# A change to a kernel

A Trainium2 kernel in Tile. Each change is traced through the code before it is run; then its result is given, and at the end why.

## The inputs

From the reference program:

~~~python
D_MODEL = 1024
BATCH = 1
SEQ = 128
DEPTH = 1
DEC_BATCH = 1
DEC_SEQ = 512
PAST_LEN = 128
GRID_W = 64
MLA_HEADS = 8
QK_NOPE = 128
QK_ROPE = 64
V_HEAD = 128
Q_LORA = 256
KV_LORA = 256
ROPE_BASE = 10000.0
ATTN_BLOCK = 128
SSD_HEADS = 16
SSD_HEADDIM = 64
SSD_INNER = SSD_HEADS * SSD_HEADDIM
SSD_GROUPS = 4
SSD_STATE = 64
SSD_CONV = 3
SSD_CHUNK = 128
SSD_CONV_DIM = SSD_INNER + 2 * SSD_GROUPS * SSD_STATE
D_FF = 2816
FFN_CONV = 3
EPS = 1e-6
IN_SPLITS = (Q_LORA, KV_LORA, QK_ROPE, SSD_INNER, SSD_INNER, SSD_GROUPS * SSD_STATE,
             SSD_GROUPS * SSD_STATE, 2 * SSD_HEADS, D_MODEL, D_MODEL)
IN_COLS = Q_LORA + KV_LORA + QK_ROPE + 2 * SSD_INNER + 2 * SSD_GROUPS * SSD_STATE + 2 * SSD_HEADS + 2 * D_MODEL
kernel_name = "hybrid_mla_ssd_convffn_diffusion_step"
~~~

The reference program's inputs, by name, type and shape:

~~~text
x_prompt: float32 [1, 128, 1024]
x_sample: float32 [1, 512, 1024]
c: float32 [1, 1024]
cache_ckv: float32 [1, 1, 128, 256]
cache_krope: float32 [1, 1, 128, 64]
state_ssd: float32 [1, 1, 2, 16, 64, 64]
c_ctx: float32 [1024]
w_ada: float32 [1, 1024, 6144]
b_ada: float32 [1, 6144]
norm_attn_g: float32 [1, 1024]
w_in: float32 [1, 1024, 5216]
q_norm_g: float32 [1, 256]
kv_norm_g: float32 [1, 256]
w_uq: float32 [1, 256, 1536]
w_ukv: float32 [1, 256, 2048]
w_o_mla: float32 [1, 1024, 1024]
ssd_conv_w: float32 [1, 3, 1536]
ssd_conv_b: float32 [1, 1536]
ssd_dt_bias: float32 [1, 2, 16]
ssd_A_log: float32 [1, 2, 16]
ssd_D: float32 [1, 16]
ssd_norm_g: float32 [1, 1024]
w_o_ssd: float32 [1, 1024, 1024]
w_out: float32 [1, 1024, 1024]
norm_ffn_g: float32 [1, 1024]
w_up: float32 [1, 1024, 5632]
ffn_conv_w: float32 [1, 3, 5632]
ffn_conv_b: float32 [1, 5632]
w_down: float32 [1, 2816, 1024]
final_norm_g: float32 [1024]
~~~

## The kernel

This version passes the check below. Parts that the changes do not touch are left out, as marked.

~~~python
import math
from contextlib import ExitStack
import numpy as np
import concourse.bass as bass
import concourse.tile as tile
from concourse import mybir
from concourse._compat import with_exitstack
F32 = mybir.dt.float32
F32R = mybir.dt.float32r
AF = mybir.ActivationFunctionType
ALU = mybir.AluOpType
AX = mybir.AxisListType
D = 1024
NP = 128
NS = 512
T = NP + NS
CTX = 128
KD = D // 128
H = 8
HP = H // 2
SH = 16
NG = 4
NC = T // 128
DFF = 2816
NF = DFF // 128
HALF = 384
GRID_W = 64
EPS = 1e-6
RAW = 4
WARM = 40
WARM2 = 8
NR1 = 4
SCALE = 1.0 / math.sqrt(192)
L0 = 512 - HALF
V_GATT, V_GFFN, V_GFIN, V_BADA = 0, 8, 16, 24
V_GQ, V_GKV, V_GSSD, V_DSSD = 72, 74, 76, 84
V_CW, V_CB = 92, 128
V_FW, V_FB = 140, 272
V_DTB, V_ALOG, V_EPS, V_END = 316, 348, 380, 381
@with_exitstack
def trunk_kernel(ctx: ExitStack, tc: tile.TileContext, a: dict):
    nc = tc.nc
    PE, ACT, DVE, POOL = nc.tensor, nc.scalar, nc.vector, nc.gpsimd
    cp = ctx.enter_context(tc.tile_pool(name="cp", bufs=1))
    ws = ctx.enter_context(tc.tile_pool(name="ws", bufs=2))
    pg = ctx.enter_context(tc.tile_pool(name="pg", bufs=21))
    pp = ctx.enter_context(tc.tile_pool(name="pp", bufs=2, space=bass.MemoryType.PSUM))
    uid = [0]
    def nm(s):
        uid[0] += 1
        return f"{s}{uid[0]}"
    def page(dt=F32, pool=None):
        return (pool or pg).tile([128, T], dt, tag="pgr", name=nm("pg"))
    def stage():
        return pg.tile([128, T], F32, tag="stg", name=nm("st"), bufs=2)
    def big():
        return pp.tile([128, 1024], F32, tag="big", name=nm("big"), bufs=2)
    def small():
        return pp.tile([128, 512], F32, tag="sm", name=nm("sm"), bufs=4)
    def f(x):
        return x.bitcast(F32)
    def sub(eng, out, x, hi):
        eng.tensor_tensor(out, x, f(hi), ALU.subtract)
    def split(hi, lo, src, eng=None):
        ACT.copy(hi, src)
        sub(eng or DVE, lo, src, hi)
    wn = [0]
    def wpair(pool=None, bufs=2):
        p = pool or ws
        return (
            p.tile([128, 1024], F32R, tag="whi", name=nm("whi"), bufs=bufs),
            p.tile([128, 1024], F32R, tag="wlo", name=nm("wlo"), bufs=bufs),
        )
    def wload(src, n, eng=None, pair=None):
        raw = ws.tile([128, 1024], F32, tag="raw", name=nm("raw"), bufs=RAW)
        nc.sync.dma_start(raw[:, :n], src)
        hi, lo = pair or wpair()
        split(hi[:, :n], lo[:, :n], raw[:, :n], eng or POOL)
        return hi, lo
    def mm3(outs, hi, lo, rhs, first, last):
        plan = [(hi, rhs[0]), (hi, rhs[1]), (lo, rhs[0])]
        for i, (w, r) in enumerate(plan):
            for o, s in outs:
                PE.matmul(o, w, r[:, s], start=first and i == 0, stop=last and i == 2)
    def halves(ps):
        return [(ps[:, L0:512], slice(0, HALF)), (ps[:, 512 : 512 + T - HALF], slice(HALF, T))]
    def mid(ps):
        return ps[:, L0 : L0 + T]
    GROUPS = ((0, slice(0, NP)), (1, slice(NP, T)))
    cv = cp.tile([128, KD, 2], F32)
    nc.scalar.dma_start(cv, a["cvec"])
    vec = cp.tile([128, V_END], F32)
    cons = cp.tile([128, 6 * 128], F32)
    ident, ones, le, ge, gt, lt = (cons[:, i * 128 : (i + 1) * 128] for i in range(6))
    gtr = cp.tile([128, 128], F32R)
    ltr = cp.tile([128, 128], F32R)
    eps = vec[:, V_EPS : V_EPS + 1]
    mod = cp.tile([128, 48, 2], F32)
    a1 = cp.tile([128, 8, 2], F32)
    a2 = cp.tile([128, 8, 2], F32)
    def sumsq(sqs, c):
        ps = small()
        for i in range((c.stop - c.start) // 128):
            o = c.start + i * 128
            for n, sq in enumerate(sqs):
                PE.matmul(ps[:, i : i + 1], sq[:, o : o + 128], ones[:, 0:1], start=n == 0, stop=n == len(sqs) - 1)
        return ps
    def rstd_cols(ps, n, nt):
        st = ws.tile([128, 8], F32, tag="rst", name=nm("rst"), bufs=2)[:, 0:nt]
        ACT.activation(st, ps[:, 0:nt], AF.Sqrt, bias=eps, scale=1.0 / n)
        DVE.reciprocal(st, st)
        return st
    def diag(dg, st):
        for i in range(st.shape[1]):
            DVE.tensor_scalar(dg[:, i * 128 : (i + 1) * 128], ident, st[:, i : i + 1], None, ALU.mult)
    def rstd_rows(ps, n, c):
        w = c.stop - c.start
        dg = ws.tile([128, HALF], F32, tag="dg", name=nm("dg"), bufs=1)[:, 0:w]
        diag(dg, rstd_cols(ps, n, w // 128))
        rp = small()[:, 0:w]
        PE.matmul(rp, ones, dg, start=True, stop=True)
        return rp
    dummy = cp.tile([128, 1], F32)
    def sqrt_table(x):
        ACT.activation(dummy, x[:, 0:1], AF.Sqrt)
    PARTS = (slice(0, HALF), slice(HALF, T))
    def rstd_full(sq, n, out, dg):
        st = rstd_cols(sumsq([sq], slice(0, T)), n, NC)
        diag(dg, st)
        for c in PARTS:
            rp = small()[:, 0 : c.stop - c.start]
            PE.matmul(rp, ones, dg[:, c], start=True, stop=True)
            ACT.copy(out[:, c], rp)
    def add_sq(acc, x, sq):
        ACT.activation(sq, x, AF.Square)
        if acc is not None:
            POOL.tensor_tensor(sq, sq, acc, ALU.add)
        return sq
    def ada_mm(js, raws=None):
        n = len(js)
        ps = small()
        for i, j in enumerate(js):
            raw = raws[i] if raws else ws.tile([128, 1024], F32, tag="raw", name=nm("raw"), bufs=RAW)
            nc.sync.dma_start(raw, a["w_ada"][j])
            for s in range(2):
                for g in range(4):
                    k = 2 * g + s
                    PE.matmul(
                        ps[32 * g : 32 * g + 32, i * 128 : (i + 1) * 128],
                        cs[:, k, :],
# ... lines 151 to 155 left out
        sb = raw[:, 0 : n * 128]
        ACT.copy(sb, ps[:, 0 : n * 128])
        return ps, sb
    def ada_sum(js, ps, sb):
        n = len(js)
        pt = ps[:, 256 : 256 + n * 128]
        for i in range(n):
            c = slice(i * 128, (i + 1) * 128)
            PE.transpose(pt[:, c], sb[:, c], ident)
        st = ws.tile([128, 2, 2], F32, tag="adast", name=nm("adast"), bufs=2)
        DVE.tensor_reduce(st[:, 0:n, :], pt.rearrange("p (i g r) -> p i r g", g=4, r=32)[:, :, 0:2, :], AX.X, ALU.add)
        for i, j in enumerate(js):
            DVE.tensor_scalar(mod[:, j, :], st[:, i, :], vec[:, V_BADA + j : V_BADA + j + 1], None, ALU.add)
    def ada_rows(tiles, tile, nraw):
        crow = []
        for r in range(2):
            t = tile("crow", 2)
            nc.sync.dma_start(t, a["crow"][r : r + 1, :].to_broadcast([128, D]))
            ACT.activation(t, t, AF.Silu)
            crow.append(t)
        left = list(tiles)
        def step(after):
            j = left.pop(0)
            raw = tile("araw", nraw)
            nc.sync.dma_start(raw, a["w_adar"][j - 16])
            with tc.issue_after(after.ins):
                for r in range(2):
                    out = raw if r else tile("junk", 1)
                    DVE.scalar_tensor_tensor(out, raw, 1.0, crow[r], ALU.mult, ALU.mult, accum_out=mod[:, j, r : r + 1])
                DVE.tensor_scalar(mod[:, j, :], mod[:, j, :], vec[:, V_BADA + j : V_BADA + j + 1], None, ALU.add)
        return step
    def scale_col(out, sc, g):
        DVE.tensor_scalar(out, sc, 1.0, vec[:, g : g + 1], ALU.add, ALU.mult)
    def modulate(xn, acol, sh, hi, lo, eng):
        for r, s in GROUPS:
            DVE.tensor_scalar(xn[:, s], xn[:, s], acol[:, r : r + 1], sh[:, r : r + 1], ALU.mult, ALU.add)
        ACT.copy(hi, xn)
        sub(eng, lo, xn, hi)
    xn = []
    sqp = ctx.enter_context(ExitStack())
    tmp = sqp.enter_context(tc.tile_pool(name="tmp", bufs=3))
    warm = tmp.tile([128, 512], F32R, name="warm", bufs=1)
    wps = small()
    def warm_up(n):
        for _ in range(n):
            PE.matmul(wps, warm[:, 0:128], warm, start=True, stop=True)
    def ada_h(k):
        js = (8 + k, k)
        parts[k] = (js, *ada_mm(js, [tmp.tile([128, 1024], F32, tag="araw", name=nm("araw"), bufs=8) for _ in range(2)]))
    def ada_col(k):
        ada_sum(*parts.pop(k))
        scale_col(a1[:, k, :], mod[:, 8 + k, :], V_GATT + k)
    def norm_x(k):
        (POOL if k in (3, 5) else DVE).tensor_tensor(xn[k], xn[k], r, ALU.mult)
    def make_h(k):
        hi, lo = page(F32R), page(F32R)
        modulate(xn[k], a1[:, k, :], mod[:, k, :], hi, lo, POOL if k in (1, 3, 5) else DVE)
        hT.append((hi, lo))
    def first_raw(src, n):
        raw = ws.tile([128, 1024], F32, tag="raw", name=nm("raw"), bufs=RAW)[:, 0:n]
        nc.sync.dma_start(raw, src)
        return [t[:, 0:n] for t in wpair(tmp, 3)] + [raw]
    def first_split(w):
        split(w[0], w[1], w[2], POOL)
    parts = {}
    hT = []
    kv = [page(), page()]
    krdt = cp.tile([128, T], F32)
    cs = cp.tile([128, KD, 32], F32)
    r = tmp.tile([128, T], F32, tag="r", name="r0", bufs=2)
    dg = tmp.tile([128, T], F32, tag="r", name="dg0", bufs=2)
    with tc.manual_schedule(engines={PE.engine, ACT.engine, DVE.engine, nc.sync.engine}):
# ... lines 228 to 232 left out
        warm_up(WARM)
        for k in range(KD):
            t = page()
            nc.sync.dma_start(t, a["xT"][k])
            xn.append(t)
        nc.sync.dma_start(vec, a["vecs"])
        nc.sync.dma_start(cons, a["consts"])
        sqs = []
        for k in range(KD):
            sq = tmp.tile([128, T], F32, tag="sq", name=nm("sq"), bufs=5)
            ACT.activation(sq, xn[k], AF.Square)
            sqs.append(sq)
            if k == 3:
                POOL.tensor_tensor(sq, sq, sqs[2], ALU.add)
            elif k != 2 and k:
                DVE.tensor_tensor(sqs[0], sqs[0], sq, ALU.add)
            if k == 6:
                DVE.tensor_tensor(sqs[0], sqs[0], sqs[3], ALU.add)
        st = rstd_cols(sumsq([sqs[0]], slice(0, T)), D, NC)
        diag(dg, st)
        ada_h(0)
        first = [first_raw(a["w_ckv"][0], 1024)]
        first_split(first[0])
        first.append(first_raw(a["w_ckv"][1], 1024))
        first.append(first_raw(a["w_krdt"], 768))
        ada_col(0)
        for c in PARTS:
            rp = small()[:, 0 : c.stop - c.start]
            PE.matmul(rp, ones, dg[:, c], start=True, stop=True)
            ACT.copy(r[:, c], rp)
        first_split(first[1])
        norm_x(0)
        make_h(0)
        outs3 = [halves(big()), halves(big()), [(small()[:, 0:HALF], slice(0, HALF)), (small()[:, 0 : T - HALF], slice(HALF, T))]]
        warm_up(WARM2)
        ada_h(1)
        first_split(first[2])
        norm_x(1)
        ada_col(1)
        make_h(1)
        def first_mm(k):
            for (hi, lo, _), outs in zip(first, outs3):
                m = hi.shape[1] // KD
                s = slice(k * m, (k + 1) * m)
                mm3([(o[:m], c) for o, c in outs], hi[:, s], lo[:, s], hT[k], k == 0, k == KD - 1)
        first_mm(0)
        ada_h(2)
        ada_h(3)
        for k in range(1, KD):
            if k > 1 and k + 2 < KD:
                ada_h(k + 2)
            if k == 1:
# ... lines 285 to 287 left out
            first_mm(k)
            if k + 2 < KD:
                norm_x(k + 2)
                ada_col(k + 2)
                make_h(k + 2)
    for dst, outs in zip(kv + [krdt[:96]], outs3):
        for o, c in outs:
            ACT.copy(dst[:, c], o[: dst.shape[0]])
    ACT.copy(gtr, gt)
    ACT.copy(ltr, lt)
    sqp.close()
    def proj(src, n=128, m=128):
        hi, lo = wload(src, KD * m)
        ps = big()
        for k in range(KD):
            s = slice(k * m, (k + 1) * m)
            outs = [(o[:m], c) for o, c in halves(ps)]
            mm3(outs, hi[:, s], lo[:, s], hT[k], k == 0, k == KD - 1)
        return ps
    scr = {}
    def spill(name, m, st):
        d = tc.dram_tile([128, T], F32, name=f"scr_{name}{m}")
        nc.sync.dma_start(d, st)
        scr[name, m] = d
    def gate_tile(name, m):
        ps = proj(a["w_" + name][m])
        st = stage()
        ACT.copy(st, mid(ps))
        spill(name, m, st)
    def conv(dst, p, w, b):
        ACT.activation(dst, p, AF.Identity, bias=vec[:, b : b + 1], scale=vec[:, w + 1 : w + 2])
        for lo_, hi_ in ((0, NP), (NP, T)):
            DVE.scalar_tensor_tensor(
                dst[:, lo_ + 1 : hi_], p[:, lo_ : hi_ - 1], vec[:, w : w + 1], dst[:, lo_ + 1 : hi_], ALU.mult, ALU.add
            )
            DVE.scalar_tensor_tensor(
                dst[:, lo_ : hi_ - 1], p[:, lo_ + 1 : hi_], vec[:, w + 2 : w + 3], dst[:, lo_ : hi_ - 1], ALU.mult, ALU.add
            )
    def xbc_tile(m):
        ps = proj(a["w_xbc"][m])
        t = stage()
        conv(t, mid(ps), V_CW + 3 * m, V_CB + m)
        spill("xbc", m, t)
    tiles = [lambda m=m: xbc_tile(m) for m in range(12)]
    tiles += [lambda m=m: gate_tile("gm", m) for m in range(8)]
    per_head = [[] for _ in range(H)]
    for n, fn in enumerate(tiles):
        per_head[n * H // len(tiles)].append(fn)
    att = ExitStack()
    ost = ExitStack()
    op = ost.enter_context(tc.tile_pool(name="op", bufs=8, side="right"))
    awk = ExitStack()
    ap = awk.enter_context(tc.tile_pool(name="ap", bufs=1))
    cos = ap.tile([128, NS], F32)
    nc.scalar.dma_start(cos, a["rope"][0])
    sin = ap.tile([128, NS], F32)
    nc.scalar.dma_start(sin, a["rope"][1])
    swap = [(i + 16) % 32 for i in range(32)]
    def rope(x, pool, n=128):
        sw = pool.tile([128, NS], F32, tag="sw", name=nm("sw"))
        xs = x[:n, NP:T]
        DVE.stream_shuffle(sw[:n], xs, swap)
        POOL.tensor_tensor(sw[:n], sw[:n], sin[:n], ALU.mult)
        DVE.tensor_tensor(xs, xs, cos[:n], ALU.mult)
        DVE.tensor_tensor(xs, xs, sw[:n], ALU.add)
    def normed(srcs, gcol, n):
        sqs = []
        for i, t in enumerate(srcs):
            sq = ap.tile([128, T], F32, tag="sq", name=nm("sq"), bufs=2)
            ACT.activation(sq, t, AF.Square)
            sqs.append(sq)
        for c in PARTS:
            rp = rstd_rows(sumsq(sqs, c), n, c)
            for i, t in enumerate(srcs):
                DVE.scalar_tensor_tensor(t[:, c], t[:, c], vec[:, gcol + i : gcol + i + 1], rp, ALU.mult, ALU.mult)
    cq = []
    for i in range(2):
        ps = proj(a["w_cq"][i])
        t = page()
        ACT.copy(t, mid(ps))
        cq.append(t)
    normed(kv, V_GKV, 256)
    KT = T + CTX
    ckv = []
    for i in range(2):
        nc.scalar.dma_start(a["out_ckv"][i], kv[i][:, 0:NP])
        hi = ap.tile([128, KT], F32R, name=nm("ckvh"))
        lo = ap.tile([128, KT], F32R, name=nm("ckvl"))
        split(hi[:, 0:T], lo[:, 0:T], kv[i])
        c = ap.tile([128, CTX], F32, tag="cctx", name=nm("cctx"))
        nc.scalar.dma_start(c, a["cckvT"][i])
        split(hi[:, T:KT], lo[:, T:KT], c)
        ckv.append((hi, lo))
    normed(cq, V_GQ, 256)
    cqs = []
    for i in range(2):
        hi = ap.tile([128, T], F32R, name=nm("cqh"))
        lo = ap.tile([128, T], F32R, name=nm("cql"))
        split(hi, lo, cq[i])
        cqs.append((hi, lo))
    nc.scalar.dma_start(a["out_kr"], krdt[0:64, 0:NP])
    kr = page()
    DVE.tensor_copy(kr[0:64], krdt[0:64])
    rope(kr, ap, 64)
    nc.scalar.dma_start(kr[64:128], kr[0:64])
    krc = ap.tile([128, CTX], F32, tag="cctx", name="krc")
    nc.scalar.dma_start(krc, a["ckrT"])
    krs = (ap.tile([128, KT], F32R, name="krh"), ap.tile([128, KT], F32R, name="krl"))
    split(krs[0][:, 0:T], krs[1][:, 0:T], kr)
    split(krs[0][:, T:KT], krs[1][:, T:KT], krc)
    oT = []
    def attend(q, qr, k, v, hh, qs, ks, out, ntile):
        nk = (ks.stop - ks.start) // 128
        probs = []
        rr = slice(64 * hh, 64 * hh + 64)
        for t in range(ntile):
            qc = slice(qs + 128 * t, qs + 128 * t + 128)
            w = min(nk * 128, 320)
            parts = []
            for n0 in range(0, nk * 128, w):
                ps = small()
                parts.append((ps[:, 0:w], slice(ks.start + n0, ks.start + n0 + w)))
            mm3(parts, q[0][:, qc], q[1][:, qc], k, True, False)
            for w_, k_, rows in ((qr, krs[0], slice(0, 128)), (qr, krs[1], rr)):
                for sv, sl in parts:
                    PE.matmul(sv, w_[rows, qc], k_[rows, sl], start=False, stop=k_ is krs[1])
            st = ap.tile([128, 8], F32, tag="st", name=nm("st"), bufs=6)
            n = len(parts)
            for i, (sv, _) in enumerate(parts):
                DVE.reduce_max(st[:, i : i + 1], sv, AX.X)
            DVE.tensor_scalar(st[:, 2:3], st[:, 0:1], st[:, n - 1 : n], -SCALE, ALU.max, ALU.mult)
            p = ap.tile([128, 640], F32, tag="p", name=nm("p"), bufs=4)
            pv = p[:, 0 : nk * 128]
            for i, (sv, _) in enumerate(parts):
                ACT.activation(
                    p[:, i * w : (i + 1) * w], sv, AF.Exp, bias=st[:, 2:3], scale=SCALE, accum_out=st[:, 4 + i : 5 + i]
                )
            if n == 2:
                DVE.tensor_tensor(st[:, 4:5], st[:, 4:5], st[:, 5:6], ALU.add)
            DVE.reciprocal(st[:, 3:4], st[:, 4:5])
            DVE.tensor_scalar(pv, pv, st[:, 3:4], None, ALU.mult)
            probs.append(p)
        n = 128 * ntile
        po = small()
        for kt in range(nk):
            pt = small()
            for t in range(ntile):
                PE.transpose(pt[:, t * 128 : (t + 1) * 128], probs[t][:, kt * 128 : (kt + 1) * 128], ident)
            ph = ap.tile([128, 512], F32R, tag="pth", name=nm("pth"), bufs=2)
            pl = ap.tile([128, 512], F32R, tag="ptl", name=nm("ptl"), bufs=2)
            split(ph[:, :n], pl[:, :n], pt[:, :n])
            vt = ks.start // 128 + kt
            vc = slice(128 * hh, 128 * hh + 128)
            mm3([(po[:, :n], slice(0, n))], v[0][:, vt, vc], v[1][:, vt, vc], (ph, pl), kt == 0, kt == nk - 1)
        ACT.copy(out, po[:, :n])
    def lowrank(wh, wl, off, src, n, evac):
        w = n // 2
        parts = [(small()[:, 0:w], slice(j * w, j * w + w)) for j in range(2)]
        for i in range(2):
            s = slice(off + 128 * i, off + 128 * i + 128)
            mm3(parts, wh[:, s], wl[:, s], src[i], i == 0, i == 1)
        for p, c in parts:
            evac(p, c)
    for fn in per_head[0]:
        fn()
    per_head[0] = []
    for hp in range(HP):
        uh, ul = wload(a["w_rv"][hp], 768, DVE)
        qrt = ap.tile([128, T], F32, tag="sq", name=nm("qrt"), bufs=2)
        lowrank(uh, ul, 0, cqs, T, lambda p, c: ACT.copy(qrt[:, c], p))
        rope(qrt, ap)
        qrd = ap.tile([128, T], F32, tag="sq", name=nm("qrd"), bufs=2)
        nc.sync.dma_start(qrd[64:128], qrt[0:64])
        nc.sync.dma_start(qrd[0:64], qrt[64:128])
        qrs = []
        for hh in range(2):
            qr = ap.tile([128, T], F32R, tag=f"qr{hh}", name=nm("qr"))
            own, dup = slice(64 * hh, 64 * hh + 64), slice(64 - 64 * hh, 128 - 64 * hh)
            ACT.copy(qr[own], qrt[own])
            ACT.copy(qr[dup], qrd[dup])
            sub(POOL, qr[dup], qrd[dup], qr[dup])
            qrs.append(qr)
        v = (
            ap.tile([128, 6, 256], F32R, tag="vh", name=nm("vh")),
            ap.tile([128, 6, 256], F32R, tag="vl", name=nm("vl")),
        )
        for t2 in range(3):
            ps = small()
            for j in range(2):
                tc_ = slice((2 * t2 + j) * 128, (2 * t2 + j + 1) * 128)
                for i in range(2):
                    s = slice(256 + 256 * i, 512 + 256 * i)
                    mm3([(ps[:, j * 256 : (j + 1) * 256], s)], ckv[i][0][:, tc_], ckv[i][1][:, tc_], (uh, ul), i == 0, i == 1)
            pv = ps.rearrange("p (j n) -> p j n", j=2)
            split(v[0][:, 2 * t2 : 2 * t2 + 2, :], v[1][:, 2 * t2 : 2 * t2 + 2, :], pv)
        for hh in range(2):
            h = 2 * hp + hh
            uh, ul = wload(a["w_qk"][h], 512, DVE, pair=(page(F32R), page(F32R)) if h == 0 else None)
            q = (ap.tile([128, T], F32R, tag="qh", name=nm("qh")), ap.tile([128, T], F32R, tag="ql", name=nm("ql")))
            lowrank(uh, ul, 0, cqs, T, lambda p, c: split(q[0][:, c], q[1][:, c], p))
            k = (ap.tile([128, KT], F32R, tag="kh", name=nm("kh")), ap.tile([128, KT], F32R, tag="kl", name=nm("kl")))
            lowrank(uh, ul, 256, ckv, KT, lambda p, c: split(k[0][:, c], k[1][:, c], p))
            o = page(F32, op)
            oT.append(o)
            attend(q, qrs[hh], k, v, hh, 0, slice(0, NP), o[:, 0:NP], 1)
            attend(q, qrs[hh], k, v, hh, NP, slice(NP, KT), o[:, NP:T], 4)
            for fn in per_head[h]:
                fn()
    awk.close()
    swk = ExitStack()
    sd = swk.enter_context(tc.tile_pool(name="sd", bufs=1))
    op2 = att.enter_context(tc.tile_pool(name="op2", bufs=16))
    for h in range(H):
        o = (page(F32R, op2), page(F32R, op2))
        split(o[0], o[1], oT[h])
        oT[h] = o
    ost.close()
    xst = ExitStack()
    xp = xst.enter_context(tc.tile_pool(name="xp", bufs=8, side="right"))
    ps = small()
    for c in range(NC):
        PE.transpose(ps[:, c * 96 : (c + 1) * 96], krdt[:96, c * 128 : (c + 1) * 128], ident[:96, :96])
    dtr = ps[:, 0 : NC * 96].rearrange("p (c n) -> p c n", c=NC)[:, :, 64:96]
    S3 = [128, NC, 32]
    dt = sd.tile(S3, F32)
    e1 = sd.tile(S3, F32)
    e2 = sd.tile(S3, F32)
    e3 = sd.tile(S3, F32)
    DVE.tensor_tensor(dt, dtr, vec[:, V_DTB : V_DTB + 32].unsqueeze(1).to_broadcast(S3), ALU.add)
    ACT.activation(e1, dt, AF.Abs)
    ACT.activation(e1, e1, AF.Exp, scale=-1.0)
    DVE.tensor_scalar(e2, e1, 2.0, None, ALU.add)
    DVE.reciprocal(e2, e2)
    DVE.tensor_tensor(e1, e1, e2, ALU.mult)
    DVE.tensor_tensor(e2, e1, e1, ALU.mult)
    DVE.tensor_scalar(e3, e2, 1.0 / 17, None, ALU.mult)
    for n in (15, 13, 11, 9, 7, 5, 3):
        DVE.scalar_tensor_tensor(e3, e3, 1.0 / n, e2, ALU.add, ALU.mult)
    DVE.scalar_tensor_tensor(e3, e3, 1.0, e1, ALU.add, ALU.mult)
    DVE.tensor_scalar(dt, dt, 0.0, None, ALU.max)
    DVE.scalar_tensor_tensor(dt, e3, 2.0, dt, ALU.mult, ALU.add)
    ea = sd.tile([128, 32], F32)
    ACT.activation(ea, vec[:, V_ALOG : V_ALOG + 32], AF.Exp)
    dA = sd.tile(S3, F32)
    DVE.scalar_tensor_tensor(dA, dt, -1.0, ea.unsqueeze(1).to_broadcast(S3), ALU.mult, ALU.mult)
    dAh = sd.tile(S3, F32R)
    dAl = sd.tile(S3, F32R)
    split(dAh, dAl, dA)
    ps = small()
    PE.matmul(ps[:, 0:80], le, dA[:, :, 0:16], start=True, stop=True)
    PE.matmul(ps[:, 80:160], ge, dA[:, :, 16:32], start=True, stop=True)
    PE.matmul(ps[:, 160:320], ones, dA.rearrange("p c n -> p (c n)"), start=True, stop=True)
    ac = sd.tile(S3, F32)
    for d in range(2):
        DVE.tensor_copy(ac[:, :, 16 * d : 16 * d + 16], ps[:, 80 * d : 80 * d + 80].rearrange("p (c n) -> p c n", c=NC))
    tot = ps[:, 160:320].rearrange("p (c n) -> p c n", c=NC)
    cdec = sd.tile(S3, F32)
    ACT.activation(cdec, tot, AF.Exp)
    wd = sd.tile(S3, F32)
    DVE.tensor_tensor(wd, tot, ac, ALU.subtract)
    ACT.activation(wd, wd, AF.Exp)
    DVE.tensor_tensor(wd, wd, dt, ALU.mult)
    ACT.activation(ac, ac, AF.Exp)
    eh = sd.tile([128, NC, 64], F32R)
    split(eh[:, :, 0:32], eh[:, :, 32:64], ac)
    ps = small()
    for c in range(4):
        PE.transpose(ps[:64, c * 128 : (c + 1) * 128], f(eh)[:, c + 1, :], ident)
    eT = sd.tile([64, NS], F32R)
    ACT.copy(eT, ps[:64, :])
    self_ = sd.tile([64, SH * 128], F32R, name="sel")
    for q4 in range(4):
        st = page()[:64, 0:512]
# ... lines 561 to 563 left out
    ar = att.enter_context(tc.tile_pool(name="ar", bufs=1))
    ada_next = ada_rows((*range(16, 24), *range(40, 48)), lambda tag, bufs: ar.tile([128, D], F32, tag=tag, name=nm(tag), bufs=bufs), NR1)
    for m in range(8):
        g = page()
        nc.sync.dma_start(g, scr["gm", m])
        ACT.activation(g, g, AF.Sigmoid)
        hi, lo = wload(a["w_o_mla"][m], 1024)
        ps = big()
        for k in range(8):
            s = slice(k * 128, (k + 1) * 128)
            mm3(halves(ps), hi[:, s], lo[:, s], oT[k], k == 0, k == 7)
        t = page()
        ev = DVE.tensor_tensor(t, mid(ps), g, ALU.mult)
        d = tc.dram_tile([128, T], F32, name=f"scr_mg{m}")
        nc.sync.dma_start(d, t)
        mg.append(d)
        for _ in range(2):
            ada_next(ev)
    att.close()
    ssd = ExitStack()
    sp = swk.enter_context(tc.tile_pool(name="sp", bufs=1))
    def k2(dt=F32):
        return sp.tile([128, 512], dt, tag="k2", name=nm("k2"), bufs=9)
    xb = []
    for m in range(12):
        t = page(F32, xp) if m < 8 else sp.tile([128, T], F32, tag="bc", name=nm("bc"), bufs=4)
        nc.sync.dma_start(t, scr["xbc", m])
        ACT.activation(t, t, AF.Silu)
        xb.append(t)
    xtok = [sp.tile([128, D], F32, name=f"xtok{c}") for c in range(NC)]
    btok = [sp.tile([128, 256], F32, name=f"btok{c}") for c in range(NC)]
    for c in range(NC):
        cc = slice(c * 128, (c + 1) * 128)
        ps = small()
        for j in range(2):
            PE.transpose(ps[:, j * 128 : (j + 1) * 128], xb[8 + j][:, cc], ident)
        ACT.copy(btok[c], ps[:, 0:256])
        for m4 in range(2):
            ps = small()
            for j in range(4):
                PE.transpose(ps[:, j * 128 : (j + 1) * 128], xb[4 * m4 + j][:, cc], ident)
            ACT.copy(xtok[c][:, 512 * m4 : 512 * m4 + 512], ps)
    hf = [sp.tile([128, D], F32, name=f"hf{c}") for c in range(4)]
    nc.scalar.dma_start(hf[0][0:64], a["h0T"][0:64])
    nc.scalar.dma_start(hf[3][64:128], a["h0T"][64:128])
    for c in range(NC):
        for g in range(NG):
            if g % 2 == 0:
                ps = small()
            xw = k2().rearrange("p (d n) -> p d n", d=2)
            for d, eng in enumerate((DVE, POOL)):
                w = wd[:, c, 16 * d + 4 * g : 16 * d + 4 * g + 4].unsqueeze(2).to_broadcast([128, 4, 64])
                eng.tensor_tensor(
# ... lines 617 to 621 left out
            for d in range(2):
                PE.matmul(
                    ps[64 * d : 64 * d + 64, 256 * (g % 2) : 256 * (g % 2) + 256],
                    btok[c][:, 64 * g : 64 * g + 64],
                    xw[:, d, :],
                    start=True,
                    stop=True,
                    tile_position=(0, 64 * d),
                )
            if g % 2 == 0:
                continue
            qc = slice(512 * (g // 2), 512 * (g // 2) + 512)
            if c == 0:
                st = k2()
                ACT.copy(st, ps)
                nc.sync.dma_start(a["out_ssd"][:, qc], st)
            if 0 < c < 4:
                ACT.copy(hf[c][0:64, qc], ps[0:64])
            if c > 1:
                ACT.copy(hf[c - 2][64:128, qc], ps[64:128])
    for s in range(3):
        for d, (i, o) in ((0, (s, s + 1)), (1, (3 - s, 2 - s))):
            rows = slice(64 * d, 64 * d + 64)
            for q2 in range(2):
                t = k2()
                hs = slice(8 * q2, 8 * q2 + 8)
                cs_ = slice(512 * q2, 512 * q2 + 512)
                dec = cdec[rows, i + 1, 16 * d : 16 * d + 16][:, hs].unsqueeze(2).to_broadcast([64, 8, 64])
                DVE.tensor_tensor(
                    t[rows].rearrange("p (h n) -> p h n", h=8),
                    hf[i][rows, cs_].rearrange("p (h n) -> p h n", h=8),
                    dec,
                    ALU.mult,
                )
                DVE.tensor_tensor(hf[o][rows, cs_], hf[o][rows, cs_], t[rows], ALU.add)
    for g in range(NG):
        rows = slice(64 * (g % 2), 64 * (g % 2) + 64)
        bT, cT = xb[8 + g // 2], xb[10 + g // 2]
        cd = page()
        for d in range(2):
            nc.sync.dma_start(cd[64 * d : 64 * d + 64, NP:T], cT[rows, NP:T])
        sl, su = page(), page()
        for c0, c1 in ((0, 1), (1, NC)):
            ps = small()
            for c in range(c0, c1):
                cc = slice(c * 128, (c + 1) * 128)
                PE.matmul(ps[:, (c - c0) * 128 : (c - c0 + 1) * 128], bT[rows, cc], cT[rows, cc], start=True, stop=True)
            n = c1 - c0
            for o, msk in ((sl, le), (su, ge)):
                DVE.tensor_tensor(
                    o[:, c0 * 128 : c1 * 128].rearrange("p (c n) -> p c n", c=n),
                    ps[:, 0 : n * 128].rearrange("p (c n) -> p c n", c=n),
                    msk.unsqueeze(1).to_broadcast([128, n, 128]),
                    ALU.mult,
                )
        W = []
        for c in range(NC):
            B4 = [128, 4, 128]
            def v4(t):
                return t.rearrange("p (h n) -> p h n", h=4)
            def hb(t, d):
                return t[:, c, 16 * d + 4 * g : 16 * d + 4 * g + 4].unsqueeze(2).to_broadcast(B4)
            def rb(t):
                return t.unsqueeze(1).to_broadcast(B4)
            zp = small()
            for i, (d, src, msk, lh) in enumerate(((0, dAh, le, gtr), (0, dAl, le, gtr), (1, dAh, ge, ltr), (1, dAl, ge, ltr))):
                t = k2(F32R)
                if i % 2:
                    for h in range(4):
                        col = 16 * d + 4 * g + h
                        ACT.activation(t[:, h * 128 : (h + 1) * 128], msk, AF.Copy, scale=f(src)[:, c, col : col + 1])
                else:
                    DVE.tensor_tensor(v4(t), rb(msk), hb(f(src), d), ALU.mult)
# ... lines 695 to 742 left out
    yp = ssd.enter_context(tc.tile_pool(name="yp", bufs=16))
# ... lines 744 to 752 left out
        hi, lo = page(F32R, yp), page(F32R, yp)
        gc = vec[:, V_GSSD + m : V_GSSD + m + 1]
        ACT.activation(hi, y, AF.Identity, scale=gc)
# ... lines 756 to 761 left out
    mp = mst.enter_context(tc.tile_pool(name="mp", bufs=16, side="right"))
    mer = []
    sxs = ExitStack()
    sx = sxs.enter_context(tc.tile_pool(name="sx", bufs=1, side="right"))
    ada_next = ada_rows(range(24, 40), lambda tag, bufs: sx.tile([128, D], F32, tag=tag, name=nm(tag), bufs=bufs), 2)
# ... lines 767 to 773 left out
        whi, wlo = wload(a["w_o_ssd"][m], 1024)
        ps = big()
# ... lines 776 to 780 left out
        hi, lo = page(F32R, mp), page(F32R, mp)
# ... lines 782 to 784 left out
    def residual(dst, ps, gcol, src, cols):
        for r, g in GROUPS:
            lo_, hi_ = max(g.start, cols.start), min(g.stop, cols.stop)
            if lo_ < hi_:
                ins = DVE.scalar_tensor_tensor(
                    dst[:, lo_:hi_], ps[:, lo_ - cols.start : hi_ - cols.start], mod[:, gcol, r : r + 1], src[:, lo_:hi_], ALU.mult, ALU.add
                )
        return ins
    KEEP = 3
    def norm_part(acc, sq, c):
        return rstd_rows(sumsq([acc, sq], c), D, c)
    ssd.close()
    hold = ExitStack()
    hp_ = hold.enter_context(tc.tile_pool(name="hold", bufs=1))
    x1, x1d = [], []
    todo = []
    def out_part(m, w, x, sq, c, ps=None):
        ps = (small() if ps is None else ps)[:, 0 : c.stop - c.start]
        for k in range(8):
            s = slice(k * 128, (k + 1) * 128)
            mm3([(ps, c)], w[0][:, s], w[1][:, s], mer[k], k == 0, k == 7)
        ev = residual(x, ps, 16 + m, x, c)
        ACT.activation(sq[:, c], x[:, c], AF.Square)
        return ev
    acc = page()
    for m in range(8):
        x = hp_.tile([128, T], F32, tag="x1", name=nm("x1"), bufs=8)
# ... lines 812 to 828 left out
        x1d.append(tc.dram_tile([128, T], F32, name=f"scr_x{m}"))
# ... lines 830 to 845 left out
    for (m, w, x, sq), ps in zip(todo, ahead):
# ... lines 847 to 851 left out
    def early_part(c):
        ps = small()[:, 0 : c.stop - c.start]
        for k in range(8):
            s = slice(k * 128, (k + 1) * 128)
            mm3([(ps, c)], w[0][:, s], w[1][:, s], h2[k], k == 0, k == 7)
        ACT.copy(early[:, c], ps)
# ... lines 858 to 863 left out
    fl = ctx.enter_context(tc.tile_pool(name="fl", bufs=28))
    fr = ctx.enter_context(tc.tile_pool(name="fr", bufs=14, side="right"))
# ... lines 866 to 885 left out
        hi, lo = page(F32R, fp), page(F32R, fp)
# ... lines 887 to 893 left out
        last = m == 7
# ... lines 895 to 918 left out
    for c, ps in zip(PARTS, (small(), big())):
        ps = ps[:, 0 : c.stop - c.start]
        for k0, n, (hi, lo) in wts:
# ... lines 922 to 949 left out
def _layout(i):
    f32 = np.float32
    def cols(w, idx=None):
        kk, m = w.shape
        return np.ascontiguousarray(w.reshape(kk // 128, 128, m // 128, 128).transpose(2, 1, 0, 3)).reshape(m // 128, 128, kk)
    def vcol(v):
        return np.asarray(v).reshape(-1, 128).T
# ... lines 957 to 959 left out
    cq, ckv, kr, z, xs, bm, cm, dt, gm, gs = part
# ... lines 961 to 974 left out
    ukv = np.asarray(i["w_ukv"])[0].reshape(2, 128, H, 256)
    def kt(w, n):
        return w.transpose(2, 1, 0, 3).reshape(-1, 128, 2 * n)
    d["w_qk"] = np.ascontiguousarray(np.concatenate([kt(uq[..., :128], 128), kt(ukv[..., :128], 128)], axis=-1))
# ... lines 979 to 990 left out
    def rep(v):
        return np.broadcast_to(np.asarray(v).reshape(1, 32), (128, 32))
    def taps(w, perm=lambda t: t):
        return np.stack([vcol(perm(w[j])) for j in range(3)], axis=-1).reshape(128, -1)
    def il(v):
        return v.reshape(2, NF, 128).transpose(1, 0, 2).reshape(-1)
# ... lines 997 to 1007 left out
_OUTS = {
# ... lines 1009 to 1013 left out
def kernel(**inputs):
# ... lines 1015 to 1019 left out
    aps = {n: nc.dram_tensor(n, v.shape, F32, kind="ExternalInput").ap() for n, v in arrays.items()}
    for n, s in _OUTS.items():
        aps[n] = nc.dram_tensor(n, s, F32, kind="ExternalOutput").ap()
# ... lines 1023 to 1026 left out
    ckv = np.ascontiguousarray(np.asarray(res["out_ckv"]).reshape(256, NP).T)
    kr = np.ascontiguousarray(np.asarray(res["out_kr"]).T)
    st = np.asarray(res["out_ssd"]).reshape(2, 64, SH, 64).transpose(0, 2, 3, 1)
# ... lines 1030 to 1037 left out
~~~

## The check

Each version is built for the chip and then run in the instruction-level simulator with its race detector on. The run must end, and the outputs must be finite and agree with the reference within bounds. A version can fail by a data race, a semaphore race, a deadlock, NaN or inf, wrong values, a read of memory that it has not written, or a refusal by the build. The simulator fills memory that was never written with NaN and refuses most reads of bytes that still belong to an earlier tile. Tile gives a tile its slot at its first write; tiles of one tag take their slots in the order in which the code first writes them, while other ready work may be reordered; a deadlock over slots is found when the kernel is built.

## Change 1, to the kernel above

~~~diff
--- before.py
+++ after.py
@@ -32,6 +32,10 @@
 NR1 = 4
 SCALE = 1.0 / math.sqrt(192)
 L0 = 512 - HALF
+FILL0, F_R0, F_A0 = 16, 4, 4
+F_S, F_P, F_R, F_Q, F_K = (0, 1, 1, 1), 1, 1, 1, 1
+LAG, F_T, F_V, F_E, F_W = 2, (0, 1), (1, 1, 1, 1, 1), 1, 0
+OWN = (0,)
 V_GATT, V_GFFN, V_GFIN, V_BADA = 0, 8, 16, 24
 V_GQ, V_GKV, V_GSSD, V_DSSD = 72, 74, 76, 84
 V_CW, V_CB = 92, 128
@@ -323,16 +327,25 @@
             DVE.scalar_tensor_tensor(
                 dst[:, lo_ : hi_ - 1], p[:, lo_ + 1 : hi_], vec[:, w + 2 : w + 3], dst[:, lo_ : hi_ - 1], ALU.mult, ALU.add
             )
-    def xbc_tile(m):
-        ps = proj(a["w_xbc"][m])
-        t = stage()
-        conv(t, mid(ps), V_CW + 3 * m, V_CB + m)
-        spill("xbc", m, t)
-    tiles = [lambda m=m: xbc_tile(m) for m in range(12)]
-    tiles += [lambda m=m: gate_tile("gm", m) for m in range(8)]
-    per_head = [[] for _ in range(H)]
-    for n, fn in enumerate(tiles):
-        per_head[n * H // len(tiles)].append(fn)
+    def steps():
+        for name, m in [("xbc", m) for m in range(12)] + [("gm", m) for m in range(8)]:
+            hi, lo = wload(a["w_" + name][m], 1024)
+            ps = big()
+            for k in range(KD):
+                s = slice(k * 128, (k + 1) * 128)
+                mm3(halves(ps), hi[:, s], lo[:, s], hT[k], k == 0, k == KD - 1)
+                if k == KD - 1:
+                    t = stage()
+                    if name == "xbc":
+                        conv(t, mid(ps), V_CW + 3 * m, V_CB + m)
+                    else:
+                        ACT.copy(t, mid(ps))
+                    spill(name, m, t)
+                yield
+    stream = steps()
+    def fill(n):
+        for _ in range(n):
+            next(stream, None)
     att = ExitStack()
     ost = ExitStack()
     op = ost.enter_context(tc.tile_pool(name="op", bufs=8, side="right"))
@@ -396,50 +409,44 @@
     split(krs[0][:, 0:T], krs[1][:, 0:T], kr)
     split(krs[0][:, T:KT], krs[1][:, T:KT], krc)
     oT = []
-    def attend(q, qr, k, v, hh, qs, ks, out, ntile):
-        nk = (ks.stop - ks.start) // 128
-        probs = []
+    def scores(q, qr, k, hh, c0, ks, p):
+        n = ks.stop - ks.start
         rr = slice(64 * hh, 64 * hh + 64)
-        for t in range(ntile):
-            qc = slice(qs + 128 * t, qs + 128 * t + 128)
-            w = min(nk * 128, 320)
-            parts = []
-            for n0 in range(0, nk * 128, w):
-                ps = small()
-                parts.append((ps[:, 0:w], slice(ks.start + n0, ks.start + n0 + w)))
-            mm3(parts, q[0][:, qc], q[1][:, qc], k, True, False)
-            for w_, k_, rows in ((qr, krs[0], slice(0, 128)), (qr, krs[1], rr)):
-                for sv, sl in parts:
-                    PE.matmul(sv, w_[rows, qc], k_[rows, sl], start=False, stop=k_ is krs[1])
-            st = ap.tile([128, 8], F32, tag="st", name=nm("st"), bufs=6)
-            n = len(parts)
-            for i, (sv, _) in enumerate(parts):
-                DVE.reduce_max(st[:, i : i + 1], sv, AX.X)
-            DVE.tensor_scalar(st[:, 2:3], st[:, 0:1], st[:, n - 1 : n], -SCALE, ALU.max, ALU.mult)
-            p = ap.tile([128, 640], F32, tag="p", name=nm("p"), bufs=4)
-            pv = p[:, 0 : nk * 128]
-            for i, (sv, _) in enumerate(parts):
-                ACT.activation(
-                    p[:, i * w : (i + 1) * w], sv, AF.Exp, bias=st[:, 2:3], scale=SCALE, accum_out=st[:, 4 + i : 5 + i]
-                )
-            if n == 2:
-                DVE.tensor_tensor(st[:, 4:5], st[:, 4:5], st[:, 5:6], ALU.add)
-            DVE.reciprocal(st[:, 3:4], st[:, 4:5])
-            DVE.tensor_scalar(pv, pv, st[:, 3:4], None, ALU.mult)
-            probs.append(p)
-        n = 128 * ntile
-        po = small()
-        for kt in range(nk):
-            pt = small()
-            for t in range(ntile):
-                PE.transpose(pt[:, t * 128 : (t + 1) * 128], probs[t][:, kt * 128 : (kt + 1) * 128], ident)
-            ph = ap.tile([128, 512], F32R, tag="pth", name=nm("pth"), bufs=2)
-            pl = ap.tile([128, 512], F32R, tag="ptl", name=nm("ptl"), bufs=2)
-            split(ph[:, :n], pl[:, :n], pt[:, :n])
-            vt = ks.start // 128 + kt
-            vc = slice(128 * hh, 128 * hh + 128)
-            mm3([(po[:, :n], slice(0, n))], v[0][:, vt, vc], v[1][:, vt, vc], (ph, pl), kt == 0, kt == nk - 1)
-        ACT.copy(out, po[:, :n])
+        qc = slice(c0, c0 + 128)
+        w = min(n, 320)
+        parts = []
+        for n0 in range(0, n, w):
+            ps = small()
+            parts.append((ps[:, 0:w], slice(ks.start + n0, ks.start + n0 + w)))
+        mm3(parts, q[0][:, qc], q[1][:, qc], k, True, False)
+        for w_, k_, rows in ((qr, krs[0], slice(0, 128)), (qr, krs[1], rr)):
+            for sv, sl in parts:
+                PE.matmul(sv, w_[rows, qc], k_[rows, sl], start=False, stop=k_ is krs[1])
+        st = ap.tile([128, 8], F32, tag="st", name=nm("st"), bufs=6)
+        n = len(parts)
+        for i, (sv, _) in enumerate(parts):
+            DVE.reduce_max(st[:, i : i + 1], sv, AX.X)
+        DVE.tensor_scalar(st[:, 2:3], st[:, 0:1], st[:, n - 1 : n], -SCALE, ALU.max, ALU.mult)
+        for i, (sv, _) in enumerate(parts):
+            ACT.activation(
+                p[:, i * w : (i + 1) * w], sv, AF.Exp, bias=st[:, 2:3], scale=SCALE, accum_out=st[:, 4 + i : 5 + i]
+            )
+        if n == 2:
+            DVE.tensor_tensor(st[:, 4:5], st[:, 4:5], st[:, 5:6], ALU.add)
+        DVE.reciprocal(st[:, 3:4], st[:, 4:5])
+        DVE.tensor_scalar(p, p, st[:, 3:4], None, ALU.mult)
+    def flip(probs, kt):
+        n = 128 * len(probs)
+        pt = small()
+        for t, p in enumerate(probs):
+            PE.transpose(pt[:, t * 128 : (t + 1) * 128], p[:, kt * 128 : (kt + 1) * 128], ident)
+        ph = ap.tile([128, 512], F32R, tag="pth", name=nm("pth"), bufs=2)
+        pl = ap.tile([128, 512], F32R, tag="ptl", name=nm("ptl"), bufs=2)
+        split(ph[:, :n], pl[:, :n], pt[:, :n])
+        return ph, pl
+    def values(po, n, v, hh, vt, pt, first, last):
+        vc = slice(128 * hh, 128 * hh + 128)
+        mm3([(po[:, :n], slice(0, n))], v[0][:, vt, vc], v[1][:, vt, vc], pt, first, last)
     def lowrank(wh, wl, off, src, n, evac):
         w = n // 2
         parts = [(small()[:, 0:w], slice(j * w, j * w + w)) for j in range(2)]
@@ -448,10 +455,7 @@
             mm3(parts, wh[:, s], wl[:, s], src[i], i == 0, i == 1)
         for p, c in parts:
             evac(p, c)
-    for fn in per_head[0]:
-        fn()
-    per_head[0] = []
-    for hp in range(HP):
+    def rope_queries(hp):
         uh, ul = wload(a["w_rv"][hp], 768, DVE)
         qrt = ap.tile([128, T], F32, tag="sq", name=nm("qrt"), bufs=2)
         lowrank(uh, ul, 0, cqs, T, lambda p, c: ACT.copy(qrt[:, c], p))
@@ -467,6 +471,8 @@
             ACT.copy(qr[dup], qrd[dup])
             sub(POOL, qr[dup], qrd[dup], qr[dup])
             qrs.append(qr)
+        return qrs, uh, ul
+    def pair_values(uh, ul):
         v = (
             ap.tile([128, 6, 256], F32R, tag="vh", name=nm("vh")),
             ap.tile([128, 6, 256], F32R, tag="vl", name=nm("vl")),
@@ -480,19 +486,65 @@
                     mm3([(ps[:, j * 256 : (j + 1) * 256], s)], ckv[i][0][:, tc_], ckv[i][1][:, tc_], (uh, ul), i == 0, i == 1)
             pv = ps.rearrange("p (j n) -> p j n", j=2)
             split(v[0][:, 2 * t2 : 2 * t2 + 2, :], v[1][:, 2 * t2 : 2 * t2 + 2, :], pv)
-        for hh in range(2):
-            h = 2 * hp + hh
-            uh, ul = wload(a["w_qk"][h], 512, DVE, pair=(page(F32R), page(F32R)) if h == 0 else None)
-            q = (ap.tile([128, T], F32R, tag="qh", name=nm("qh")), ap.tile([128, T], F32R, tag="ql", name=nm("ql")))
-            lowrank(uh, ul, 0, cqs, T, lambda p, c: split(q[0][:, c], q[1][:, c], p))
-            k = (ap.tile([128, KT], F32R, tag="kh", name=nm("kh")), ap.tile([128, KT], F32R, tag="kl", name=nm("kl")))
-            lowrank(uh, ul, 256, ckv, KT, lambda p, c: split(k[0][:, c], k[1][:, c], p))
+        return v
+    def queries_keys(h, between):
+        uh, ul = wload(a["w_qk"][h], 512, DVE, pair=(page(F32R), page(F32R)) if h in OWN else None)
+        q = (ap.tile([128, T], F32R, tag="qh", name=nm("qh")), ap.tile([128, T], F32R, tag="ql", name=nm("ql")))
+        lowrank(uh, ul, 0, cqs, T, lambda p, c: split(q[0][:, c], q[1][:, c], p))
+        between()
+        k = (ap.tile([128, KT], F32R, tag="kh", name=nm("kh")), ap.tile([128, KT], F32R, tag="kl", name=nm("kl")))
+        lowrank(uh, ul, 256, ckv, KT, lambda p, c: split(k[0][:, c], k[1][:, c], p))
+        return q, k
+    fill(FILL0)
+    with tc.manual_schedule(engines={PE.engine}):
+        qrs, uh, ul = rope_queries(0)
+        fill(F_R0)
+        v = pair_values(uh, ul)
+        q, k = queries_keys(0, lambda: None)
+        fill(F_A0)
+        ctx_keys, keys = slice(0, NP), slice(NP, KT)
+        for h in range(H):
+            hh = h % 2
+            probs = []
+            for t in range(4):
+                p = ap.tile([128, 640], F32, tag="p", name=nm("p"), bufs=4)
+                scores(q, qrs[hh], k, hh, NP + 128 * t, keys, p)
+                probs.append(p)
+                fill(F_S[t])
+            pc = ap.tile([128, 128], F32, tag="pc", name=nm("pc"))
+            scores(q, qrs[hh], k, hh, 0, ctx_keys, pc)
+            fill(F_P)
+            vn = v
+            nxt = h + 1 < H
+            if nxt and hh:
+                qrs, uh, ul = rope_queries((h + 1) // 2)
+                fill(F_R)
+            if nxt:
+                q, k = queries_keys(h + 1, lambda: fill(F_Q))
+            fill(F_K if nxt else F_K + 2)
             o = page(F32, op)
             oT.append(o)
-            attend(q, qrs[hh], k, v, hh, 0, slice(0, NP), o[:, 0:NP], 1)
-            attend(q, qrs[hh], k, v, hh, NP, slice(NP, KT), o[:, NP:T], 4)
-            for fn in per_head[h]:
-                fn()
+            po = small()
+            pts = []
+            for kt in range(LAG):
+                pts.append(flip(probs, kt))
+                fill(F_T[kt])
+            for kt in range(5):
+                values(po, 512, v, hh, 1 + kt, pts[kt], kt == 0, kt == 4)
+                if kt + LAG < 5:
+                    pts.append(flip(probs, kt + LAG))
+                elif kt + LAG == 5:
+                    ptc = flip([pc], 0)
+                fill(F_V[kt])
+            ACT.copy(o[:, NP:T], po)
+            po = small()
+            values(po, 128, v, hh, 0, ptc, True, True)
+            ACT.copy(o[:, 0:NP], po[:, :128])
+            fill(F_E)
+            if nxt and hh:
+                v = pair_values(uh, ul)
+                fill(F_W)
+        fill(1000)
     awk.close()
     swk = ExitStack()
     sd = swk.enter_context(tc.tile_pool(name="sd", bufs=1))
~~~

### Trace

1. The hunks, in order.
 - Constants: FILL0, F_R0, F_A0 = 16, 4, 4; F_S = (0,1,1,1); F_P, F_R, F_Q, F_K = 1 each; LAG = 2; F_T = (0,1); F_V five ones; F_E = 1, F_W = 0; OWN = (0,).
 - `xbc_tile` and the per-head lists become the generator `steps()`: 20 tiles of 8 steps, each tile one `wload` (tags raw, whi, wlo), one `big()`, one `stage()`. `fill(n)` advances it n steps.
 - `attend` is cut into `scores`, `flip`, `values` (tags sm, st, p, pth, ptl; new tag pc, [128,128] F32).
 - `rope_queries`, `pair_values`, `queries_keys` are made from the loop body (tags sq, sw, qr0, qr1, vh, vl, qh, ql, kh, kl, whi, wlo).
 - The head loop is software-pipelined under `tc.manual_schedule(engines={PE.engine})`, so PE executes in written order there; the other engines are still scheduled.

2. The generator. The first `next` runs `wload`, `big()` and the k=0 products, then yields. The eighth runs k=7, the evacuation and the spill, then yields. So after n steps in total a tile is open exactly when n mod 8 is not 0. Accumulation flags are k == 0 and k == 7 inside one `big()`. Interleaved groups sit in other PSUM tiles, and two live tiles share no bank, so no `start` clears the bits of another group. That place holds.

3. `scores` widths. For `keys` = slice(128, 768), n = 640, w = 320, two `small()` tiles; `p` is 640 wide and `DVE.tensor_scalar(p, p, ...)` covers 640 columns, all written by the two Exp calls. For `ctx_keys`, n = w = 128 and `pc` is 128 wide. With one part, `st[:, n - 1 : n]` is column 0, written by the one `reduce_max`. No unwritten byte is read.

4. `flip` and `values`. `flip(probs, kt)` transposes 128-column block kt of four tiles into 512 columns; the value block is `1 + kt`, which is key block 128 + 128·kt. `flip([pc], 0)` gives 128 columns with block 0, the context keys of `ctx_keys`. Indices agree with the old `vt = ks.start // 128 + kt`.

5. Does LAG = 2 overrun pth and ptl, two slots each? Flips 0 and 1 take both. values(0) is written before flip(2), values(1) before flip(3), values(2) before flip(4), values(3) before the `ptc` flip (kt = 3 gives kt + LAG = 5). Every third allocation follows, on PE, the last reader of the slot it needs. PSUM sm: `po` plus one `pt` at a time stays under four; the parts of `scores` and `lowrank` come in twos and drain on ACT and DVE. These close.

6. One-slot tags. `queries_keys(h + 1)` rewrites qh, ql, kh, kl after all five `scores` of head h. `rope_queries` rewrites qr0 and qr1 only when `hh` is 1, after that head's last `scores`. `pair_values` rewrites vh and vl after the last `values`. `pc` is rewritten in the next head after `ptc` was made. All readers precede on PE.

7. Tags whi and wlo: `wpair` has `bufs=2` in `ws`, shared by the stream, by `rope_queries`, and by `queries_keys` for any h not in OWN. Can three holders be live at once? `uh, ul` of `rope_queries` are read again by `mm3(..., (uh, ul), ...)` in `pair_values`. In the prologue that read comes soon. In the loop it stands after all values of the odd head, with `queries_keys(h + 1, ...)` in between. That needs the step counts.

8. Prologue count. `fill(FILL0)` gives 16: two tiles, closed. `rope_queries(0)` takes one slot. `fill(F_R0)` gives 20: stream tile 2 opens in the other slot. `pair_values` ends the rope pair. `queries_keys(0)` uses pages because 0 is in OWN. `fill(F_A0)` gives 24: tile 2 closed.

9. Head 0, hh = 0. F_S adds 3, giving 27 with tile 3 open; F_P gives 28. There is no rope call. `queries_keys(1)` takes the second slot, which is free. F_Q inside gives 29, and the later key products end that pair. F_K gives 30, F_T 31, F_V 36 (tile 3 closes at 32, tile 4 opens at 33 into a free slot), F_E 37. No hang here.

10. Head 1, hh = 1. F_S adds 3: 40, tile 4 closed. `fill(F_P)` gives 41: tile 5 opens and takes one slot. `rope_queries(1)` takes the other for `w_rv[1]`. `fill(F_R)` gives 42: tile 5 at its second step, still with six steps of reads of `hi` and `lo` to come. Next is `queries_keys(2, ...)`: `pair=... if h in OWN else None`, and 2 is not in OWN, so `wload` calls `wpair()` and wants a third slot.

11. Which event frees one? Tile 5 frees its slot after step 48. Six more steps from 42 are F_Q (43), F_K (44), F_T (45), F_V (46, 47, 48); all but F_Q are written after the whole of `queries_keys(2)`, and F_Q is written after its query products. The rope pair is freed after `pair_values(uh, ul)`, written at the end of head 1. Both are later on PE than `lowrank(uh, ul, 0, cqs, ...)` for head 2.

12. Could PE run those later steps first? Inside the manual block PE keeps the written order, so the first product of head 2 stands before them. It reads `uh`, written by `ACT.copy(hi, src)`, whose destination has no slot. The cycle is: head-2 query product waits for that ACT copy; the copy waits for a slot; the slot waits for PE instructions behind the query product. Freedom on ACT, POOL or DVE does not break it, since every freeing reader is on PE.

13. Could the slots be counted too tightly? The own-page path covers only h = 0, and `wpair` is called with its defaults elsewhere, `p = pool or ws`, `bufs=2`. The stream has 160 steps, so at 42 it is not exhausted. The third request is therefore certain.

14. Remaining places. The page pool draws the same two extra pages at h = 0. New space is pc, 512 bytes per partition; the total cannot be formed here because unprinted lines hold other tiles. New operands keep the forms of the old ones: PSUM is read by ACT and DVE only, and POOL gets SBUF inputs only. No data race shows, since all waits are generated.

15. Weighing: the arithmetic and tag lifetimes hold except whi and wlo in head 1, where stream tile 5, the rope pair and the head-2 pair compete for two slots under a fixed PE order. This does not depend on timing, and slot allocation meets it when the kernel is built, before any output exists. The forecast is a deadlock over slots.

Verdict before the run: it deadlocks (chance of passing: 4 in 100).

### Result

The version deadlocked.

~~~text
DeadlockException: Deadlock detected!
Tile whi263_1742 (needed by I-1744, InstTensorCopy from kernel.py::69) is waiting for a slot of tag 'whi' of pool 'ws' (bufs=2); all of that tag's slots are held by whi249_1684, whi253_1697.
Tile raw369_2342 (needed by I-2343, InstDMACopy from kernel.py::80) is waiting for a slot of tag 'raw' of pool 'ws' (bufs=4); all of that tag's slots are held by raw262_1740, raw294_1895, raw323_2101, raw335_2161.
If the tiles on a line above must be live at the same time, raise bufs= for their tag or give some of them another tag.
  line 1075, in kernel: with _tile.TileContext(nc) as tc:
~~~

## Trying a fix

Step 10 found it: `whi263` is head 2's pair, fed by `raw262`; `whi249` is stream tile 5 and `whi253` the rope pair. The `raw369` line follows from that stall. Heads 4 and 6 repeat the three-holder overlap, so `OWN` must list them too.

~~~diff
--- before.py
+++ after.py
@@ -36,5 +36,5 @@
 F_S, F_P, F_R, F_Q, F_K = (0, 1, 1, 1), 1, 1, 1, 1
 LAG, F_T, F_V, F_E, F_W = 2, (0, 1), (1, 1, 1, 1, 1), 1, 0
-OWN = (0,)
+OWN = (0, 2, 4, 6)
 V_GATT, V_GFFN, V_GFIN, V_BADA = 0, 8, 16, 24
 V_GQ, V_GKV, V_GSSD, V_DSSD = 72, 74, 76, 84
~~~

Heads 2, 4 and 6 now take pages, leaving two `ws` slots for the stream and the rope pair; odd heads meet only the stream. Of 21 pages, `hT` keeps 16; `kv`, `cq` and `kr` are finished, so five can serve each pair, and 512 columns fit in 640. No pool grows. The remaining risk is a later fault hidden by the build failure. Chance of passing: 88 in 100.

The patched version passed the check.

The run confirms that pages for heads 2, 4 and 6 end the deadlock and that `pc` fits; it was not run on a chip. The patch cures the fault: the pipelining and PE order stay, and it gives up only spare pages. Which of the three heads needed it was not tried separately. Raising `bufs` of `whi` and `wlo` to 3 is another place, untested, costing 8 KiB per partition.

## Why change 1 failed

The rule, from the code and the message: a build deadlocks when a tile finds all slots of its tag held and the release of each of them stands, on an engine with a fixed order, behind the work that needs the tile.

In the earlier kernel, `v` was built before the `w_qk` load, stream tiles ran whole, before the head loop or at the end of a head, and PE had no fixed order there.

On a chip. The build stops while the instructions are being ordered, so no program exists and nothing reaches a chip.

The trace in hindsight. The forecast was right. Steps 10 to 13 decided it; recounted, 24, 37, 40, 41 and 42 hold. The message also bears out the wait in step 12, since the blocked instruction is the copy in `split`; the PE order comes from the code.

Step 5 is false in "`po` plus one `pt` at a time". F_T[0] is 0, so flip 1 follows flip 0 at once; two `pt` can be undrained beside `po`, three of the four `sm` slots, so its conclusion stands. Step 13's "called with its defaults elsewhere" holds for `wload` only: `first_raw` calls `wpair(tmp, 3)`, but those tiles lie in pool `tmp`, closed before the head loop, so the third request is unchanged.

Step 15 is too narrow where it excepts whi and wlo "in head 1" only. By the same count, head 3 asks for the head-4 pair at step 69 with tile 8 and the rope pair open. In head 5 the count is 96 after `fill(F_R)`, so no stream tile is open when the head-6 pair is asked for. There the third request would be that of stream tile 12, opened by `F_Q` at step 97 before the key products of head 6.

The raw line is a consequence the trace did not foresee. Step 14 left the space total open because of unprinted lines; the patched version fits.

To carry over. When a loop is software-pipelined with an engine in a fixed order, count for each tag with few slots the holders open at every new request. Where they fill the slots, check that the release of at least one of them does not stand behind the work that needs the new tile.
